# A change to a kernel

A Trainium2 kernel in raw Bass. Each change is traced through the code before it is run; then its result is given, and at the end why.

## The inputs

From the reference program:

~~~python
D_MODEL = 1024
BATCH = 1
SEQ = 256
DEPTH = 1
PLE_DIM = 256
MOBA_HEADS = 8
MOBA_HEAD_DIM = D_MODEL // 16
MOBA_WIDTH = MOBA_HEADS * MOBA_HEAD_DIM
MOBA_BLOCK = 256
MOBA_TOPK = 3
MOBA_Q_CHUNK = 64
RET_HEADS = 4
RET_HEAD_DIM = D_MODEL // 8
RET_WIDTH = RET_HEADS * RET_HEAD_DIM
RET_CHUNK = 256
MIX_WIDTH = MOBA_WIDTH + RET_WIDTH
IN_PROJ_WIDTH = 3 * MOBA_WIDTH + 4 * RET_WIDTH
SEQ_PAD_MULTIPLE = 256
D_FF = 2816
CONV_WIDTH = 3
RMS_EPS = 1e-6
GN_EPS = 1e-5
CHUNK = 64
EPS = 1e-6
ROPE_THETA = 10000.0
A_HEADS = 8
A_DK = 64
A_DV = 64
CONV_K = 4
B_HEADS = 8
B_KV_HEADS = 2
B_HD = 64
IDX_HEADS = 8
IDX_HD = 64
TOPK_MAX = 256
N_GROUPS = 4
EXPERTS_PER_GROUP = 4
N_EXPERTS = N_GROUPS * EXPERTS_PER_GROUP
TOPK_IN_GROUP = 2
D_EXPERT = 256
A_QK_W = A_HEADS * A_DK
A_V_W = A_HEADS * A_DV
B_Q_W = B_HEADS * B_HD
B_KV_W = B_KV_HEADS * B_HD
CONV_W = 2 * A_QK_W + A_V_W
D_IN = sum(n for _, n in IN_SPLITS)
_drawn_inputs = setup_inputs
def setup_inputs(seed=0):
    out = dict(first_inputs(seed))
    for name, value in second_inputs(seed + 1).items():
        if name != "x":
            out[name + "_2"] = value
    return out
def setup_inputs(seed=0):
    import zlib
    import numpy as np
    out = dict(_drawn_inputs(seed))
    spreads = {}
    factors = {'ret_norm': 3.156,
     'conv_b': 2.995,
     'ple_norm': 20.898,
     'b_gate_2': 8.0,
     'a_norm_g_2': 13.444,
     'b_router_group_2': 40.295,
     'b_router_expert_2': 20.314,
     'final_norm_g_2': 8.005,
     'norm2_g_2': 3.646}
    for name, (base, spread) in spreads.items():
        noise = np.random.default_rng([zlib.crc32(name.encode()), seed]).standard_normal(out[name].shape)
        drawn = base * np.exp(spread * noise) if base else spread * noise
        out[name] = jnp.asarray(drawn.astype(out[name].dtype))
    for name, factor in factors.items():
        out[name] = (out[name] * factor).astype(out[name].dtype)
    return out
~~~

## The kernel

This version passes the check below. Parts that the changes do not touch are left out, as marked.

~~~python
from contextlib import ExitStack
import numpy as np
import concourse.bass as bass
from concourse import mybir
from concourse.alu_op_type import AluOpType as ALU
F32 = mybir.dt.float32
F32R = mybir.dt.float32r
I32 = mybir.dt.int32
ACT = mybir.ActivationFunctionType
AX_X = mybir.AxisListType.X
P = 128
S = 256
NT = S // P
# ... lines 14 to 27 left out
RMS_EPS = 1e-6
# ... lines 29 to 78 left out
def weight_stream(a):
# ... lines 80 to 91 left out
    up, gate, down = feature_block(a["w_up"][0]), feature_block(a["w_gate"][0]), row_block(a["w_down"][0])
    for i in range(FFN_STEPS):
        for f in (4 * i, 4 * i + 2):
            qs += up[f:f + 2] + gate[f:f + 2]
# ... lines 96 to 98 left out
    qs += up[f:] + gate[f:] + ple + down[f:]
# ... lines 100 to 221 left out
    row, column = i[:, None] % CHUNK, np.arange(CHUNK)[None, :]
    near = row // 16 == column // 16
    out[:, CON["tri_c"]] = row <= column
    out[:, CON["upper_c"]] = row > column
    out[:, CON["near_c"]] = near & (row > column)
    out[:, CON["near_tc"]] = near & (row < column)
    out[:, CON["far_c"]] = ~near & (row > column)
    out[:, CON["ident_c"]] = row == column
    out[:, CON["key_limit"]] = np.where((i[:, None] < CHUNK) & (i[None, :] >= CHUNK), -1e38, 0.0)
    out[:, CON["prior"]] = N_EXPERTS - np.arange(N_EXPERTS)
    out[:, CON["chunk_ones"]] = i[:, None] // CHUNK == i[None, :] // CHUNK
    return out
def program(nc, weights, smalls, x_in, p_in, vec_in, rows, con_in, slot_in, sel_in, pos_in, out):
    ctx = ExitStack()
    with ctx:
        made = {}
        def sem(name):
            if name not in made:
                made[name] = ctx.enter_context(nc.semaphore(name))
            return made[name]
        def sb(name, cols, dt=F32):
            return ctx.enter_context(nc.sbuf_tensor(name, [P, cols], dt))
        raw = sb("raw", RING * QUARTER)
        w_hi = sb("w_hi", RING * QUARTER, F32R)
        w_lo = sb("w_lo", RING * QUARTER, F32R)
        h_at = nc.sbuf_base
        h_hi = sb("h_hi", KD * S, F32R)
        h_lo = sb("h_lo", KD * S, F32R)
        g_hi = sb("g_hi", KD * S, F32R)
        g_lo = sb("g_lo", KD * S, F32R)
        p_at = nc.sbuf_base
        p_hi = sb("p_hi", PLE_CHUNKS * S, F32R)
        p_lo = sb("p_lo", PLE_CHUNKS * S, F32R)
        sm_hi = sb("sm_hi", KD * 44, F32R)
        sm_lo = sb("sm_lo", KD * 44, F32R)
        h_hi, h_lo, g_hi, g_lo = (x[:, :].rearrange("p (k s) -> p k s", s=S) for x in (h_hi, h_lo, g_hi, g_lo))
        p_hi, p_lo = (x[:, :].rearrange("p (k s) -> p k s", s=S) for x in (p_hi, p_lo))
        x_sb = sb("x_sb", NT * D)
        x3 = x_sb[:, :].rearrange("p (t n) -> p t n", t=NT)
        tok_at = nc.sbuf_base
        tok = sb("tok", NT * D)
        tok3 = tok[:, :].rearrange("p (t n) -> p t n", t=NT)
        vec = sb("vec", VEC_N)
        row = sb("row", ROW_N)
        con = sb("con", CON_KEPT)
        stat = sb("stat", 160)
        work_at = nc.sbuf_base
        work = sb("work", ARENA)
        def carve(at, *sizes):
            got = []
            for n in sizes:
                got.append(work[:, at:at + n])
                at += n
            assert at <= ARENA, at
            return got
        roots = stat[:, 64:96].rearrange("p (t n) -> p t n", t=NT)
        agg = stat[:, 112:128].rearrange("p (g s) -> p g s", s=2)
        bank = [ctx.enter_context(nc.psum_tensor(f"bank{i}", [P, 512], F32)) for i in range(8)]
# ... lines 280 to 285 stand in the diff
            return vec[:, VEC[name].start + i:VEC[name].start + i + n]
        (moba_p, moba_pt) = carve(0, 768, 768)
        (mq, mk, mv, rq, rk, rv, rg, rg_tanh, bias, ret_s, con1, p_raw, small_raw) = carve(
            1536, 1024, 1024, 1024, 1024, 1024, 1024, 1024, 1024, HEADS * S, 768, CON_N - CON_KEPT, PLE_CHUNKS * S, KD * 44)
        dist, decay = con1[:, 0:S], con1[:, S:]
        mq, mk, rq, rk = (a.rearrange("p (f s) -> p f s", s=S) for a in (mq, mk, rq, rk))
        mv, rv, rg, rg_tanh = (a.rearrange("p (t n) -> p t n", t=NT) for a in (mv, rv, rg, rg_tanh))
        bias = bias.rearrange("p (h s) -> p h s", s=S)
        (conv, act, ple, _, norm_row) = carve(1536, 2 * 512, 2 * 512, NT * D, NT * 512, D)
        conv = conv.rearrange("p (b f s) -> p b f s", b=2, s=S)
        act = act.rearrange("p (b n) -> p b n", b=2)
        ple3 = ple.rearrange("p (t n) -> p t n", t=NT)
        gain_squares = carve(1536, NT * D)[0].rearrange("p (t n) -> p t n", t=NT)
        cos, sin = carve(ARENA - 512, S, S)
        (angle, turns) = carve(ARENA - 1024, S, S)
        (aq, ak, av, az, gates) = carve(1536, 1024, 1024, 1024, 1024, 2 * KD * S)
        aq, ak, av, gates = (a.rearrange("p (f s) -> p f s", s=S) for a in (aq, ak, av, gates))
        az = az.rearrange("p (t n) -> p t n", t=NT)
        (bq, iq, bk, ik, bv, _, index, masks) = carve(
            ATTENTION, 1024, 1024, 512, S, S, 2048, NT * S, NT * S)
        (ik_bv,) = carve(ATTENTION + 2560, 512)
        bq, iq, bk, ik = (a.rearrange("p (f s) -> p f s", s=S) for a in (bq, iq, bk, ik))
        bv = bv.rearrange("p (t n) -> p t n", t=NT)
        index, masks = (a.rearrange("p (t n) -> p t n", t=NT) for a in (index, masks))
        squares = [carve(ATTENTION + at, 512)[0] for at in (3584, 4096, 4608, 7168)]
        roots_wide = [carve(ATTENTION + at, 1024)[0].rearrange("p (t n) -> p t n", t=NT) for at in (3584, 7168)]
        def half_stream(t, g):
            got = {}
            for name, at, c in (("near", 0, CHUNK), ("near_t", 256, CHUNK), ("square", 512, CHUNK), ("pair", 768, P),
                                ("far", 1280, CHUNK), ("qk_t", 1536, CHUNK), ("m_both", 0, P), ("u", 0, CHUNK)):
                (x,) = carve(ATTENTION + 1792 * (2 * t + g) + at, 4 * c)
                got[name] = x.rearrange("p (m c) -> p m c", c=c)
            return got
        delta = [[half_stream(t, g) for g in range(2)] for t in range(NT)]
        r_sb = [carve(at, 1024)[0].rearrange("p (h c) -> p h c", c=P) for at in (ATTENTION + 7168, 0)]
        k_dec = [carve(at, 512)[0].rearrange("p (h c) -> p h c", c=HD) for at in (ATTENTION + 8448, 1024)]
        (state,) = carve(ATTENTION + 8192, S)
        v_new, o_tmp = (carve(ATTENTION + 7168 + 512 * i, 512)[0].rearrange("p (g n) -> p g n", g=2) for i in range(2))
        w_t = [carve(ATTENTION + 3584 * t + 256, 512)[0].rearrange("p (m c) -> p m c", c=P) for t in range(NT)]
        g_upper, g_tri = ([carve(ATTENTION + 3584 * t + 1792 * i + 768, 512)[0].rearrange("p (h c) -> p h c", c=CHUNK)
                           for t in range(NT)] for i in range(2))
        for of, at, name in ((g_upper, 0, "g_upper_first"), (g_tri, 4 * PLE_CHUNKS * S, "g_tri_first")):
            of[0] = nc.alloc_sbuf_tensor_at(name, [P, PLE_CHUNKS * S], F32, offset=p_at + at)[:, :].rearrange(
                "p (h c) -> p h c", c=CHUNK)
        first_decay = {"near": g_upper[0], "near_t": g_tri[0]}
        (o_squares,) = carve(ATTENTION, 1024)
        (_, _, _, _, e_act, selectors, comb, comb_t, route, slot_con, slot_route, logit_rows) = carve(0, TILES * D, TILES * D, NT * SLOTS, TILES * S, 1024, DENSE * P, NT * N_EXPERTS, S, 354, SLOT_CON_N,
                          200, S)
        def rounded(name, of, at, cols):
            return nc.alloc_sbuf_tensor_at(name, [P, cols], F32R, offset=of + 4 * at)[:, :]
        slot_hi, slot_lo = (rounded(f"slot_{n}", work_at, i * TILES * D, TILES * D) for i, n in enumerate(("hi", "lo")))
        y_hi, y_lo = (x.rearrange("p (t n) -> p t n", t=TILES) for x in (slot_hi, slot_lo))
        slot_hi, slot_lo = (x.rearrange("p (t k c) -> p k t c", t=TILES, c=P) for x in (slot_hi, slot_lo))
        one_hot = rounded("one_hot", work_at, 2 * TILES * D, NT * SLOTS).rearrange("p (t n) -> p t n", t=NT)
        one_hot_t = rounded("one_hot_t", work_at, 2 * TILES * D + NT * SLOTS, TILES * S).rearrange("p (t n) -> p t n", t=TILES)
        slot_silu, slot_act = e_act[:, 0:S], e_act[:, S:2 * S]
        spare = nc.alloc_sbuf_tensor_at("spare", [P, 4 * QUARTER], F32, offset=h_at)
# ... lines 343 to 401 left out
        def _(sp):
            for t in range(NT):
                sp.dma_start(x3[:, t, :], x_in[t * P:(t + 1) * P, :]).then_inc(sem("x_loaded"), 16)
# ... lines 405 to 462 left out
        def _(act_e):
# ... lines 464 to 489 left out
            def prepare_root():
                act_e.wait_ge(sem("constants_made"), 1)
                nc.scalar.activation(eps[:, 2:3], eps[:, 0:1], ACT.Sqrt)
            def prepare_tanh():
                nc.scalar.activation(eps[:, 3:4], eps[:, 0:1], ACT.Tanh)
            def second_squares():
                nc.scalar.activation(tok3[:, 1, :], x3[:, 1, :], ACT.Square, scale=D ** -0.5, accum_out=stat[:, 1:2])\
# ... lines 497 to 500 left out
                nc.scalar.activation(stat[:, 2:4], stat[:, 0:2], ACT.Sqrt, bias=eps[:, 0:1]).then_inc(sem("norm_rooted"), 1)
# ... lines 502 to 563 left out
            nc.scalar.activation(stat[:, 128:136], agg[:, :, 1], ACT.Sqrt, bias=eps[:, 1:2]).then_inc(sem("other_roots"), 1)
# ... lines 565 to 572 left out
            act_e.wait_ge(sem("pair_free1"), 8)
            act_e.wait_ge(sem("pair_free0"), 10)
            second_squares()
            act_e.dma_start(norm_row, rows["final_norm"].partition_broadcast(P)).then_inc(sem("norm_row_loaded"), 16)
            def conv_first(b, i, n_up, f):
                for j in range(2):
                    act_e.wait_ge(sem("root_applied"), n_up * 2 + 1)
                    nc.scalar.activation(conv[:, i, j, :], pair_u[i][0][:, j * S:(j + 1) * S], ACT.Identity,
                                         bias=fvec("conv_b", f + j), scale=fvec("conv_w", (f + j) * 3 + 2))\
                        .then_inc(sem("conv_first"), 1)
            def fvec(name, i):
                return vec[:, bass.ds(i + VEC[name].start, 1)]
            pair_u = [pair(1), pair(0)]
            def gelu(i, n_up):
                act_e.wait_ge(sem(f"pair_free{1 - i}"), n_up - i + 9 + 2 * i)
                nc.scalar.activation(pair_u[i][0][:, :], conv[:, i, :, :], ACT.Gelu_apprx_tanh).then_inc(sem("gelu_done"), 1)
            def act_hi(i, n_up):
                act_e.wait_ge(sem(f"pair_free{1 - i}"), n_up - i + 10 + 2 * i)
                nc.scalar.copy(g_hi[:, 2 * i:2 * i + 2, :], pair_u[i][1][:, :]).then_inc(sem("act_hi_done"), 1)
            def ffn_up(i, q0, base, n_up, f):
                for q in range(4):
                    hi(q0 + q + LEAD, base)
                    if q == 1:
                        conv_first(base + q0, i, n_up, f)
                gelu(i, n_up)
                act_hi(i, n_up)
            def ffn_step(base, n, f):
                ffn_up(0, 0, base, n, f)
                ffn_up(1, 4, base, n + 1, f + 2)
                for q in range(8, 12):
                    hi(q + LEAD, base)
            assert 4 * B_FFN % RING == 0 and 4 * B_FFN_LAST % RING == 0
            ffn_step(4 * B_FFN, 0, 0)
            with act_e.Fori(1, FFN_STEPS) as i:
                ffn_step(i * 12 + 4 * B_FFN, i * 2, i * 4)
            act_e.wait_ge(sem("angles_ready"), 2)
            nc.scalar.activation(cos, angle, ACT.Sin)
            nc.scalar.activation(sin, turns, ACT.Sin).then_inc(sem("rope_tables"), 1)
            ffn_up(0, 0, 4 * B_FFN_LAST, 2 * FFN_STEPS, 4 * FFN_STEPS)
            for q in range(4 * B_PLE_DOWN, 4 * B_PLE_GATE):
                hi(q + LEAD)
            norm_hi(2, "ple_norm", range(4))
            prepare_root()
            norm_hi(2, "ple_norm", range(4, KD))
            hi(4 * B_PLE_GATE + LEAD)
            act_e.wait_ge(sem("x_summed"), 4)
            second_squares()
            def ple_tanh(c, t):
                if c == 0:
                    act_e.wait_ge(sem("quarter_done"), 4 * B_PLE_GATE + 4)
                elif t == 0:
                    act_e.wait_ge(sem("tile_ready"), 2 * TILE_NORMS.index(3) + 1)
                else:
                    act_e.wait_ge(sem("quarter_done"), 4 * B_PLE_GATE + 8)
                gate = pair(22 + c)[t][:, :]
                nc.scalar.activation(gate, gate, ACT.Tanh, scale=stat[:, 26 + t:27 + t]).then_inc(sem("ple_tanh_ready"), 1)
            def gained_squares(c, t):
                act_e.wait_ge(sem("gained"), NT * c + t + 1)
                of = slice(c * 512, (c + 1) * 512)
                nc.scalar.activation(gain_squares[:, t, of], ple3[:, t, of], ACT.Square, scale=D ** -0.5,
# ... lines 633 to 643 stand in the diff
            act_e.wait_ge(sem("roots_halved"), 2)
            for t in range(NT):
                ple_tanh(0, t)
            for q in range(4, 6):
                hi(first + q)
            for t in range(NT):
                gained_squares(0, t)
# ... lines 651 to 658 stand in the diff
            ple_tanh(1, 1)
            norm_hi_tile(3, "norm1", 0, range(4))
            hi(first + 7)
            norm_hi_tile(3, "norm1", 0, range(4, KD))
            prepare_root()
            gained_squares(1, 1)
            plain_squares(1, 1)
            double_root(1)
            for q in range(8, 10):
                hi(first + q)
            norm_hi_tile(3, "norm1", 1, range(KD))
            for q in range(10, 12):
                hi(first + q)
            for t in range(NT):
                act_e.wait_ge(sem("quarter_done"), 4 * B_AZ + 4)
                nc.scalar.activation(tok3[:, t, 512:D], pair(24)[t][:, :], ACT.Tanh, scale=0.5).then_inc(sem("az_tanh_ready"), 1)
            act_e.wait_ge(sem("first_out"), NT)
            def store(b, u, dsts):
                for i, dst in enumerate(dsts):
                    act_e.wait_ge(sem("quarter_done"), 4 * b + 4)
                    nc.scalar.copy(dst, pair(u)[i][:, :]).then_inc(sem("unturned_stored"), 1)
            def conv2_first(n, dst, fs=range(4)):
                for f in fs:
                    act_e.wait_ge(sem("quarter_done"), 4 * (B_AQ + n) + f // 2 * 2 + 2)
                    nc.scalar.activation(dst[:, f, :], pair(28 + n)[f // 2][:, f % 2 * S:(f % 2 + 1) * S], ACT.Copy,
                                         scale=v("conv_w2", (4 * n + f) * 4 + 3)).then_inc(sem("conv2_first"), 1)
            def silu2(n, src, halves=(0, 1)):
                for i in halves:
                    u = 28 + n
                    act_e.wait_ge(sem(f"pair_free{u % 2}"), 2 * (u // 2) + i + 1)
                    nc.scalar.activation(pair(u)[i][:, :], src[:, 2 * i:2 * i + 2, :], ACT.Tanh, scale=0.5)\
                        .then_inc(sem("silu_tanh_ready"), 1)
            def index_relu(x):
                for odd in range(2):
                    act_e.wait_ge(sem("index_scores"), 2 * x + odd + 1)
                    nc.scalar.activation(bank[4 + odd][:, :], bank[4 + odd][:, :], ACT.Relu).then_inc(sem("index_relu"), 1)
            def gate_tanh(i):
                for f in range(4):
                    act_e.wait_ge(sem("quarter_done"), 4 * (B_GATES + i) + 4)
                    k = 4 * i + f
                    ins = nc.scalar.activation(gates[:, k, :], pair(31 + i)[f // 2][:, f % 2 * S:(f % 2 + 1) * S], ACT.Tanh,
                                               scale=0.5, bias=gate_bias[:, k:k + 1])
                    if f % 2:
                        ins.then_inc(sem(f"pair_free{(31 + i) % 2}"), 1)
            act_e.wait_ge(sem("constants_made"), 2)
            def merged_hi(f):
                act_e.wait_ge(sem("merged"), f + 1)
                nc.scalar.activation(h_hi[:, 2 * f:2 * f + 2, :], gates[:, 2 * f:2 * f + 2, :], ACT.Copy, scale=0.5)\
                    .then_inc(sem("merged_hi_done"), 1)
            def delta_stage(n, stage, t, g):
                d, first = delta[t][g], 4 + 2 * g
                def copy(dst, src):
                    nc.scalar.copy(dst, src).then_inc(sem(f"delta_scalar{g}"), 1)
                if DELTA_SCALAR[stage]:
                    act_e.wait_ge(sem(f"delta_ready{g}"), n + 1)
                if stage == "square":
                    copy(d["square"], bank_part(first, 0, CHUNK))
                elif stage == "fourth":
# ... lines 717 to 736 left out
            def root():
                act_e.wait_ge(sem("square_sums"), 1)
                act_e.wait_ge(sem("constants_made"), 3)
                sums = bank[4][:, 0:32].rearrange("p (t n) -> p t n", t=NT)
                for i in range(2):
                    of = slice(8 * i, 8 * i + 8)
                    nc.scalar.activation(roots[:, :, of], sums[:, :, of], ACT.Sqrt, scale=(float(HD), 1.0)[i],
                                         bias=root_bias[:, i:i + 1]).then_inc(sem("rooted"), 1)
                act_e.wait_ge(sem("small_made"), 2)
                nc.scalar.activation(beta_root[:, :, :], beta[:, :, :], ACT.Sqrt).then_inc(sem("rooted"), 1)
            for q in range(4 * B_IQ, 4 * B_WOUT2):
# ... lines 748 to 774 left out
                if tick == 4 * (B_PROJ - B_IQ) + 2:
                    prepare_root()
                    act_e.wait_ge(sem("other_sums"), 2)
                    nc.scalar.activation(stat[:, 96:112], stat[:, 64:80], ACT.Sqrt, scale=1.0 / HD, bias=eps[:, 0:1])\
# ... lines 779 to 825 left out
            act_e.wait_ge(sem("pair_free1"), 40)
# ... lines 827 to 894 left out
            for c in range(2):
                for t in range(NT):
                    act_e.wait_ge(sem("x_summed"), 8 + NT * c + t + 1)
                    of = slice(c * 512, (c + 1) * 512)
                    nc.scalar.activation(final_squares[:, t, of], x3[:, t, of], ACT.Square, scale=D ** -0.5,
                                         accum_out=final_stat[:, c, t:t + 1]).then_inc(sem("final_squares"), 1)
            act_e.wait_ge(sem("final_made"), 1)
            nc.scalar.activation(final_stat[:, 3, :], final_stat[:, 2, :], ACT.Sqrt).then_inc(sem("final_scalar"), 1)
# ... lines 903 to 908 left out
        def _(pe):
# ... lines 910 to 987 left out
            def turn_half(n, c):
                for k in range(4 * c, 4 * c + 4):
                    for t in range(NT):
                        ins = nc.tensor.transpose(bank[turned_bank(n, k)][:, k % 2 * S + t * P:k % 2 * S + (t + 1) * P],
                                                  x3[:, t, k * P:(k + 1) * P], ident)
# ... lines 993 to 1064 left out
            def keep_warm(to, count, x=con[:, 0:2 * P]):
                for i in range(count):
                    mm(bank[to][:, 0:x.shape[1]], x[:, 0:P], x, start=True, stop=True, skip_group_check=True)
            pe.wait_ge(sem("warm_ready"), 1)
            keep_warm(3, 11, warm)
# ... lines 1070 to 1073 left out
            keep_warm(3, 4, warm)
            spread_root(0, 2)
            keep_warm(3, 6, warm)
# ... lines 1077 to 1120 left out
            for n, (c, f) in enumerate(WOUT_ORDER):
                if f == 0:
                    await_pair(7 + c)
                if n == 3:
                    pe.wait_ge(sem("constants_loaded"), 16 * N_CONSTANT_LOADS)
                    keep_warm(5, 6)
# ... lines 1127 to 1142 left out
                    first_quarter(base + q0, norm, pair(1 - i)[0][:, 0:S])
                for f in range(0 if norm is None else 1, 4):
                    if norm is not None and f == 3:
                        spread_root(norm, 4)
                    feature_quarter(base + q0 + f, q0 + f, pair(1 - i)[f // 2][:, f % 2 * S:(f % 2 + 1) * S])
            def down_block(base, q0, n_up, start, stop, count=4):
                for k in range(count):
                    if k % 2 == 0:
                        pe.wait_ge(sem("act_lo_done"), n_up + k // 2 + 1)
                    row_quarter(base + q0 + k, q0 + k, bank[4:8], (g_hi, g_lo), k, start and k == 0,
                                stop and k == count - 1)
            def ffn_step(base, n, start):
                up_block(base, 0, 0, n + 8, 1 if start else None)
                up_block(base, 4, 1, n + 10)
                if start:
                    pe.wait_ge(sem("root_row_ready"), 2)
                down_block(base, 8, n, start, False)
            ffn_step(4 * B_FFN, 0, True)
            with pe.Fori(1, FFN_STEPS) as i:
                ffn_step(i * 12 + 4 * B_FFN, i * 2, False)
            n = 2 * FFN_STEPS
            up_block(4 * B_FFN_LAST, 0, 0, n + 8)
            pe.wait_ge(sem("pair_free0"), n + 10)
            pe.wait_ge(sem("p_split"), 2)
            q = 4 * B_PLE_DOWN
            for t in range(NT):
                if t == 1:
                    pe.wait_ge(sem("act_lo_done"), n + 1)
                for k in range(2):
                    await_quarter(q + k)
                    for c in range(2):
                        ins = three(bank[2 * t + c][:, :], [x[:, c * 512:(c + 1) * 512] for x in quarter(q + k)],
                                    [x[:, k, t * P:(t + 1) * P] for x in (p_hi, p_lo)], k == 0, k == 1, False)
                    if t == 1:
                        ins.then_inc(sem("quarter_done"), 1)
            pe.wait_ge(sem("act_lo_done"), n + 1)
            for c in range(2):
                for k in range(2):
                    await_quarter(q + 2 + k)
                    for t in range(NT):
                        ins = three(bank[4 + 2 * t + c][:, :], [x[:, c * 512:(c + 1) * 512] for x in quarter(q + 2 + k)],
                                    [x[:, k, t * P:(t + 1) * P] for x in (g_hi, g_lo)], False, k == 1, False)
                    if c:
                        ins.then_inc(sem("quarter_done"), 1)
                        if k == 0:
                            pe.wait_ge(sem("x_summed"), NT)
                            turn_half(2, 0)
                if c == 0:
                    ins.then_inc(sem("down_half_done"), 1)
            def turn_last(f):
                if f == 1:
                    pe.wait_ge(sem("x_summed"), 2 * NT)
                    turn_half(2, 1)
            token_project(B_PLE_GATE, 22, norm=2, beside=turn_last)
            await_pair(23)
            for t in range(NT):
                for f in range(4):
# ... lines 1200 to 1212 stand in the diff
            pe.wait_ge(sem("constants_loaded"), 16 * N_CONSTANT_LOADS)
            def small_project(norm, at, n, done, small_rows):
                for k in range(KD):
                    pe.wait_ge(sem("h_lo_done"), KD * norm + max(k + 1, 2))
                    c = slice(at + k * n, at + (k + 1) * n)
                    ins = three(bank[4][0:n, 0:S], (sm_hi[:, c], sm_lo[:, c]), [x[:, k, :] for x in (h_hi, h_lo)],
                                k == 0, k == KD - 1, True)
                ins.then_inc(sem("small_rows_ready"), 1)
                pe.wait_ge(sem("small_rows_stored"), 1 + (norm == 4))
                for t in range(NT):
                    ins = nc.tensor.transpose(bank[4][:, t * n:(t + 1) * n], small_rows[0:n, t * P:(t + 1) * P],
                                              ident[0:n, 0:n])
                ins.then_inc(sem(done), 1)
            small_project(3, 0, 24, "small_ready", small_rows)
            def rotate(r):
                src = (iq[:, 0:2, :], iq[:, 2:4, :], ik[:, 0:1, :], bk[:, :, :], bq[:, 0:2, :], bq[:, 2:4, :])[r]
                pe.wait_ge(sem("unturned_stored"), 2 * (r // 2) + 2)
                if r == 0:
                    pe.wait_ge(sem("small_stored"), 1)
                if r >= 2:
                    pe.wait_ge(sem("rope_added"), 2 * (r - 2) + 2)
                n = S if r == 2 else 512
                mm(bank[6 + r % 2][:, 0:n], con[:, CON["rotate"]], src, start=True, stop=True)\
                    .then_inc(sem("rotated"), 1)
            def index_scores(x):
                t, keys = (0, P) if x == 0 else (1, S)
                heads = range(8) if x == 0 else range(4 * (x - 1), 4 * x)
                if x == 0:
                    pe.wait_ge(sem("rope_added"), 6)
                for odd in (0, 1):
                    if x:
                        pe.wait_ge(sem("index_added"), ((0, 0), (4, 8), (10, 12))[x][odd])
                    for j, h in enumerate(heads[odd::2]):
                        at = HD * odd
                        ins = mm(bank[4 + odd][:, j * keys:(j + 1) * keys], iq[at:at + HD, h // 2, t * P:(t + 1) * P],
                                 ik[at:at + HD, 0, 0:keys], start=True, stop=True)
                    ins.then_inc(sem("index_scores"), 1)
            def kv_project(b, u):
                await_pair(u)
                for f in range(3):
                    second_beside(4 * (b - B_IQ) + f)
                    feature_quarter(4 * b + f, 4 * b + f, pair(u)[f // 2][:, f % 2 * S:(f % 2 + 1) * S])
                q = 4 * b + 3
                second_beside(4 * (b - B_IQ) + 3)
                await_quarter(q)
                w = [x.rearrange("p (k c) -> p k c", c=P) for x in quarter(q)]
                for t in range(NT):
                    for k in range(KD):
                        ins = three(pair(u)[1][:, S + t * P:S + (t + 1) * P], [x[:, k, :] for x in w],
                                    [x[:, k, t * P:(t + 1) * P] for x in (h_hi, h_lo)], k == 0, k == KD - 1, False)
                ins.then_inc(sem("quarter_done"), 1)
            def second_beside(tick):
                if tick == 4:
                    decay_sums()
                if tick == 5:
                    delta_decay(0, 0)
                if tick == 6:
# ... lines 1270 to 1470 left out
            for i in range(2):
                for f in range(4):
                    q = 4 * (B_PROJ + i) + f
                    second_beside(q - 4 * B_IQ)
                    if i == 1 and f == 0:
                        keep_warm(4, 4)
                        pe.wait_ge(sem("o_gated"), NT)
                        mix_turn(0)
                        keep_warm(7, 6)
# ... lines 1480 to 1501 left out
            def first_expert():
# ... lines 1503 to 1510 left out
                def gate(f, ks):
                    await_quarter(q + f)
                    return half_quarter(q + f, q + f, pair(1)[0][:, f * S:(f + 1) * S], ks, 4)
                gate(0, range(4))
# ... lines 1515 to 1517 left out
                gate(0, range(4, KD)).then_inc(sem("quarter_done"), 1)
# ... lines 1519 to 1523 left out
                gate(1, range(KD)).then_inc(sem("quarter_done"), 1)
# ... lines 1525 to 1561 left out
            pe.wait_ge(sem("pair_free1"), 42)
# ... lines 1563 to 1677 left out
        def _(dve):
            V = nc.vector
            chain = [0]
            def link(ins):
                chain[0] += 1
                ins.then_inc(sem("vector_link"), 1)
                dve.wait_ge(sem("vector_link"), chain[0])
            def rsqrt(y, root, v_, done=None, count=1):
                link(V.reciprocal(y, root))
                link(V.tensor_tensor(root, y, y, ALU.mult))
                link(V.scalar_tensor_tensor(root, root, -0.5, v_, ALU.mult, ALU.mult))
                ins = V.scalar_tensor_tensor(y, root, 1.5, y, ALU.add, ALU.mult)
                if done:
                    ins.then_inc(sem(done), 1)
                    dve.wait_ge(sem(done), count)
                else:
                    link(ins)
            def rsqrt_in(y, root, v_, last=None):
                link(V.reciprocal(y, root))
                link(V.tensor_tensor(v_, v_, y, ALU.mult))
                link(V.scalar_tensor_tensor(v_, v_, -0.5, y, ALU.mult, ALU.mult))
                link(V.scalar_tensor_tensor(y if last is None else last, v_, 1.5, y, ALU.add, ALU.mult))
            def norm(n=None):
                V.tensor_tensor_reduce(tok3[:, 0, :], x3[:, 0, :], x3[:, 0, :], 1.0 / D, 0.0, ALU.mult, ALU.add,
# ... lines 1702 to 1705 left out
                link(V.tensor_scalar(stat[:, 6:8], stat[:, 0:2], RMS_EPS, None, ALU.add))
                dve.wait_ge(sem("norm_rooted"), norm.count)
                rsqrt(stat[:, 4:6], stat[:, 2:4], stat[:, 6:8])
                if n is not None:
                    for t in range(NT):
                        V.tensor_scalar(tok3[:, t, :], x3[:, t, :], stat[:, 4 + t:5 + t], None, ALU.mult)\
# ... lines 1712 to 1771 left out
            V.memset(eps[:, 0:1], RMS_EPS)
# ... lines 1773 to 1791 left out
            V.memset(root_bias[:, 0:1], HD * 4 * RMS_EPS)
            V.memset(root_bias[:, 1:2], 4 * RMS_EPS).then_inc(sem("constants_made"), 1)
# ... lines 1794 to 1841 left out
            rsqrt_in(stat[:, 136:144], stat[:, 128:136], bank[4][:, 0:8])
# ... lines 1843 to 1854 left out
            def add_pair(done, u, c):
                for t in range(NT):
                    dve.wait_ge(sem("quarter_done"), done)
                    V.tensor_tensor(x3[:, t, c * 512:(c + 1) * 512], pair(u)[t][:, :], x3[:, t, c * 512:(c + 1) * 512],
# ... lines 1859 to 1862 left out
            dve.wait_ge(sem("pair_free1"), 8)
# ... lines 1864 to 1877 left out
                    for j in range(2):
                        if back == 1:
                            dve.wait_ge(sem("conv_first"), n_up * 2 + 2)
                        c, u = conv[:, i, j, back:S], pair_u[i][0][:, j * S:(j + 1) * S - back]
                        ins = V.scalar_tensor_tensor(c, u, fvec("conv_w", (f + j) * 3 + 2 - back), c, ALU.mult, ALU.add)
                        if back == 1:
                            ins.then_inc(sem("conv_step"), 1)
                ins.then_inc(sem(f"pair_free{1 - i}"), 1)
                dve.wait_ge(sem("gelu_done"), n_up + 1)
                x = act[:, i, :].rearrange("p (f s) -> p f s", s=S)
                V.tensor_tensor(x, u_, root_rows, ALU.mult).then_inc(sem("root_applied"), 1)
                dve.wait_ge(sem("root_applied"), n_up * 2 + 2)
                dve.wait_ge(sem("quarter_done"), b + 4)
                V.tensor_tensor(pair_u[i][1][:, :], act[:, i, :], pair_u[i][1][:, :], ALU.mult)\
                    .then_inc(sem(f"pair_free{1 - i}"), 1)
                dve.wait_ge(sem("act_hi_done"), n_up + 1)
                V.tensor_tensor(g_lo[:, 2 * i:2 * i + 2, :], pair_u[i][1][:, :].rearrange("p (f s) -> p f s", s=S),
                                g_hi[:, 2 * i:2 * i + 2, :].bitcast(F32), ALU.subtract).then_inc(sem("act_lo_done"), 1)
            b = 4 * B_FFN
            ffn_up(b, 0, 0, 0)
            ffn_up(b + 4, 1, 1, 2)
            dve.wait_ge(sem("positions_loaded"), 16)
            link(V.tensor_copy(angle, turns.bitcast(I32)))
            link(V.tensor_scalar(angle, angle, v("inv_freq"), None, ALU.mult))
            for dst, shift in ((sin, 0.0), (cos, 0.25)):
                link(V.tensor_scalar(dst, angle, 1 / (2 * np.pi), shift, ALU.mult, ALU.add))
                link(V.tensor_scalar(dst, dst, ROUND, -ROUND, ALU.add, ALU.add))
            for dst, whole, shift in ((turns, sin, 0.0), (angle, cos, np.pi / 2)):
                link(V.scalar_tensor_tensor(dst, whole, -TWO_PI[0], angle, ALU.mult, ALU.add))
                link(V.scalar_tensor_tensor(dst, whole, -TWO_PI[1], dst, ALU.mult, ALU.add))
                link(V.scalar_tensor_tensor(dst, whole, -TWO_PI[2], dst, ALU.mult, ALU.add))
                if shift:
                    link(V.tensor_scalar(dst, dst, shift, None, ALU.add))
                V.tensor_scalar(dst, dst, 3.1415925, -3.1415925, ALU.min, ALU.max).then_inc(sem("angles_ready"), 1)
            with dve.Fori(1, FFN_STEPS) as i:
                ffn_up(i * 12 + b, 0, i * 2, i * 4)
                ffn_up(i * 12 + (b + 4), 1, i * 2 + 1, i * 4 + 2)
            ffn_up(4 * B_FFN_LAST, 0, 2 * FFN_STEPS, 4 * FFN_STEPS)
            for t in range(NT):
                for c in range(2):
                    dve.wait_ge(sem("quarter_done"), 4 * B_PLE_DOWN + 2)
                    V.tensor_copy(ple3[:, t, c * 512:(c + 1) * 512], bank[2 * t + c][:, :])\
                        .then_inc(sem(f"pair_free{t}"), 1)
            for c in range(2):
                if c == 0:
                    dve.wait_ge(sem("down_half_done"), 1)
                else:
                    dve.wait_ge(sem("quarter_done"), 4 * B_PLE_DOWN + 4)
                for t in range(NT):
                    part = x3[:, t, c * 512:(c + 1) * 512]
                    V.tensor_tensor(part, bank[4 + 2 * t + c][:, :], part, ALU.add).then_inc(sem("x_summed"), 1)
                norm_lo(2, "ple_norm", range(4 * c, 4 * c + 4))
            dve.wait_ge(sem("x_summed"), 4)
            norm()
            V.tensor_scalar(stat[:, 26:28], stat[:, 4:6], 0.5, None, ALU.mult).then_inc(sem("roots_halved"), 1)
            def ple_add(c, t, between=lambda: None):
                of = slice(c * 512, (c + 1) * 512)
                gate = pair(22 + c)[t][:, :]
# ... lines 1936 to 1954 stand in the diff
                ple_add(0, t)
            ple_add(1, 0)
            double_norm(0)
            ple_add(1, 1, lambda: norm_lo_tile(3, "norm1", 0, range(4)))
            norm_lo_tile(3, "norm1", 0, range(4, KD))
            double_norm(1)
            norm_lo_tile(3, "norm1", 1, range(KD))
            for t in range(NT):
                V.tensor_scalar(x3[:, t, :], ple3[:, t, :], tile_stat[:, t, 11:12], None, ALU.mult).then_inc(sem("first_out"), 1)
            for t in range(NT):
                dve.wait_ge(sem("first_out"), NT)
                dve.wait_ge(sem("az_tanh_ready"), t + 1)
                V.scalar_tensor_tensor(az[:, t, :], tok3[:, t, 512:D], 1.0, pair(24)[t][:, :], ALU.add, ALU.mult)\
                    .then_inc(sem("pair_free0"), 1)
            def spread(column, n):
                return column.unsqueeze(2).broadcast_to([column.shape[0], column.shape[1], n])
            def each_of(a, n):
                return a.unsqueeze(1).broadcast_to([a.shape[0], n, a.shape[1]])
            def store_small_rows(i, n, small_rows):
                dve.wait_ge(sem("small_rows_ready"), i)
                V.tensor_copy(small_rows[0:n, :], bank[4][0:n, 0:S]).then_inc(sem("small_rows_stored"), 1)
            store_small_rows(1, 24, small_rows)
            dve.wait_ge(sem("small_ready"), 1)
            V.tensor_copy(small_tok, bank[4][:, 0:NT * 24].rearrange("p (t n) -> p t n", t=NT))\
                .then_inc(sem("small_stored"), 1)
            dve.wait_ge(sem("small_stored"), 1)
            V.tensor_scalar(index_w, small_tok[:, :, 16:24], HEADS ** -0.5 * HD ** -0.5, None, ALU.mult)\
                .then_inc(sem("index_w_ready"), 1)
            link(V.tensor_tensor(soft_a, small_tok[:, :, 8:16], each_of(row[:, ROW["dt_bias"]], NT), ALU.add))
            V.scalar_tensor_tensor(soft_b, soft_a, -1.0, soft_a, ALU.mult, ALU.min).then_inc(sem("small_made"), 1)
            dve.wait_ge(sem("soft_made"), 2)
            V.tensor_scalar(beta, beta, 0.5, 0.5, ALU.mult, ALU.add).then_inc(sem("small_made"), 1)
            link(V.scalar_tensor_tensor(decay_g, soft_a, 0.0, soft_b, ALU.max, ALU.add))
            link(V.tensor_scalar(decay_g, decay_g, -1.0, None, ALU.mult))
            V.tensor_tensor(decay_g, decay_g, each_of(rate[:, :], NT), ALU.mult).then_inc(sem("small_made"), 1)
            def rope(r):
                x = (iq[:, 0:2, :], iq[:, 2:4, :], ik[:, 0:1, :], bk[:, :, :], bq[:, 0:2, :], bq[:, 2:4, :])[r]
                n = x.shape[1]
                dve.wait_ge(sem("rotated"), r + 1)
                u = 25 + r // 2
                plain = pair(u)[(0, 1, 1, 0, 0, 1)[r]][:, 0:n * S].rearrange("p (f s) -> p f s", s=S)
                turned = bank[6 + r % 2][:, 0:n * S].rearrange("p (f s) -> p f s", s=S)
                V.tensor_tensor(turned, turned, each_of(sin, n), ALU.mult).then_inc(sem("rope_added"), 1)
                V.tensor_tensor(x, plain, each_of(cos, n), ALU.mult).then_inc(sem(f"pair_free{u % 2}"), 1)
                dve.wait_ge(sem("rope_added"), 2 * r + 1)
                dve.wait_ge(sem(f"pair_free{u % 2}"), 2 * (u // 2) + r % 2 + 1)
                V.tensor_tensor(x, x, turned, ALU.add).then_inc(sem("rope_added"), 1)
            def conv2(n, dst, halves=(0, 1)):
                u = 28 + n
                for half in halves:
                    dve.wait_ge(sem("conv2_first"), 4 * n + (2 * half + 2 if n == 2 else 4))
                    for back in (1, 2, 3):
                        for f in (2 * half, 2 * half + 1):
                            if back > 1:
                                dve.wait_ge(sem("conv2_step"), 8 * n + 4 * half + 2 * (back - 2) + f % 2 + 1)
                            c = dst[:, f, back:S]
                            src = pair(u)[half][:, f % 2 * S:(f % 2 + 1) * S - back]
# ... lines 2012 to 2252 left out
            link(V.tensor_scalar(o_sums, stat[:, 64:80], 1.0 / HD, RMS_EPS, ALU.mult, ALU.add))
# ... lines 2254 to 2257 left out
            rsqrt_in(stat[:, 80:96], stat[:, 96:112], o_sums, o_roots)
# ... lines 2259 to 2280 left out
            dve.wait_ge(sem("pair_free1"), 40)
# ... lines 2282 to 2285 left out
            for t in range(NT):
                V.tensor_scalar(tok3[:, t, :], x3[:, t, :], stat[:, 4 + t:5 + t], None, ALU.mult).then_inc(sem("x_normed"), 1)
# ... lines 2288 to 2440 left out
            for t in range(NT):
                for c in range(2):
                    dve.wait_ge(sem("quarter_done"), N_QUARTERS)
                    part = x3[:, t, c * 512:(c + 1) * 512]
# ... lines 2445 to 2457 left out
            def final_add(t, c):
                dve.wait_ge(sem("scattered"), NT * c + t + 1)
                part = x3[:, t, c * 512:(c + 1) * 512]
                V.tensor_tensor(part, (bank[0], bank[6], bank[7], bank[1])[2 * t + c][:, :], part, ALU.add)\
                    .then_inc(sem("x_summed"), 1)
            def final_gain(t, c):
                dve.wait_ge(sem("x_summed"), 8 + NT * c + t + 1)
                of = slice(c * 512, (c + 1) * 512)
                return V.tensor_tensor(tok3[:, t, of], x3[:, t, of], norm_row2[:, of], ALU.mult)
# ... lines 2467 to 2475 left out
            V.scalar_tensor_tensor(final_stat[:, 2, :], final_stat[:, 0, :], RMS_EPS, final_stat[:, 1, :], ALU.add, ALU.add)\
# ... lines 2477 to 2479 left out
            rsqrt(final_stat[:, 4, :], final_stat[:, 3, :], final_stat[:, 2, :], "final_made", 2)
# ... lines 2481 to 2513 left out
~~~

## The check

Each version is built for the chip and then run in the instruction-level simulator with its race detector on. The run must end, and the outputs must be finite and agree with the reference within bounds. A version can fail by a data race, a semaphore race, a deadlock, NaN or inf, wrong values, a read of memory that it has not written, or a refusal by the build. The simulator fills memory that was never written with NaN and refuses most reads of bytes that still belong to an earlier tile.

## Change 1, to the kernel above

~~~diff
--- before.py
+++ after.py
@@ -280,6 +280,8 @@
         ident = con[:, CON["ident"]]
         final_stat = stat[:, 32:42].rearrange("p (n t) -> p n t", t=NT)
         tile_stat = stat[:, 32:64].rearrange("p (t n) -> p t n", t=NT)
+        def tile_sums(t):
+            return bank[4 + 2 * t][:, 0:2]
         def tile_bank(t, k):
             return bank[4 + 2 * t + k // 4][:, k % 4 * P:(k % 4 + 1) * P]
         def v(name, i=0, n=1):
@@ -633,11 +635,12 @@
                                      accum_out=tile_stat[:, t, 2 + c:3 + c]).then_inc(sem("tile_squares"), 1)
             def plain_squares(c, t):
                 of = slice(c * 512, (c + 1) * 512)
+                act_e.wait_ge(sem("ple_summed"), NT * c + t + 1)
                 nc.scalar.activation(tok3[:, t, of], pair(22 + c)[t][:, :], ACT.Square, scale=D ** -0.5,
                                      accum_out=tile_stat[:, t, c:c + 1]).then_inc(sem(f"pair_free{c}"), 1)
             def double_root(t):
                 act_e.wait_ge(sem("tile_summed"), t + 1)
-                nc.scalar.activation(tile_stat[:, t, 8:10], tile_stat[:, t, 4:6], ACT.Sqrt).then_inc(sem("tile_rooted"), 1)
+                nc.scalar.activation(tile_stat[:, t, 8:10], tile_sums(t), ACT.Sqrt).then_inc(sem("tile_rooted"), 1)
             first = 4 * B_PLE_GATE + LEAD
             for q in range(1, 4):
                 hi(first + q)
@@ -651,8 +654,8 @@
                 plain_squares(0, t)
             ple_tanh(1, 0)
             prepare_root()
+            plain_squares(1, 0)
             gained_squares(1, 0)
-            plain_squares(1, 0)
             hi(first + 6)
             double_root(0)
             prepare_tanh()
@@ -1200,13 +1203,15 @@
                     ins = token_half(4 * (B_PLE_GATE + 1) + f, 23, f, t)
                 if t == 0:
                     ins.then_inc(sem("tile_ready"), 1)
-            keep_warm(7, 8)
+            keep_warm(7, 3)
             norm_turn_tile(3, 0)
+            keep_warm(7, 5)
             await_pair(24)
             for f in range(4):
                 pe.wait_ge(sem("first_h_lo"), KD * TILE_NORMS.index(3) + 2 * f + 2)
                 token_half(4 * B_AZ + f, 24, f, 0)
             norm_turn_tile(3, 1)
+            keep_warm(4, 5)
             for f in range(4):
                 pe.wait_ge(sem("h_lo_done"), KD * 3 + 2 * f + 2)
                 token_half(4 * B_AZ + f, 24, f, 1)
@@ -1936,19 +1941,21 @@
                 dve.wait_ge(sem("ple_tanh_ready"), NT * c + t + 1)
                 link(V.scalar_tensor_tensor(gate, gate, 1.0, ple3[:, t, of], ALU.add, ALU.mult))
                 between()
-                link(V.scalar_tensor_tensor(gate, gate, 0.5, x3[:, t, of], ALU.mult, ALU.add))
+                V.scalar_tensor_tensor(gate, gate, 0.5, x3[:, t, of], ALU.mult, ALU.add).then_inc(sem("ple_summed"), 1)
+                dve.wait_ge(sem("ple_summed"), NT * c + t + 1)
                 V.tensor_tensor(ple3[:, t, of], gate, norm_row[:, of], ALU.mult).then_inc(sem("gained"), 1)
             def double_norm(t):
                 x = tile_stat[:, t, :]
+                sums = tile_sums(t)
                 for c in range(2):
                     dve.wait_ge(sem(f"pair_free{c}"), 22 + t + 1)
-                link(V.scalar_tensor_tensor(x[:, 5:6], x[:, 0:1], RMS_EPS, x[:, 1:2], ALU.add, ALU.add))
+                link(V.scalar_tensor_tensor(sums[:, 1:2], x[:, 0:1], RMS_EPS, x[:, 1:2], ALU.add, ALU.add))
                 dve.wait_ge(sem("tile_squares"), NT + t + 1)
                 link(V.tensor_tensor(x[:, 6:7], x[:, 2:3], x[:, 3:4], ALU.add))
-                V.scalar_tensor_tensor(x[:, 4:5], x[:, 5:6], RMS_EPS, x[:, 6:7], ALU.mult, ALU.add)\
+                V.scalar_tensor_tensor(sums[:, 0:1], sums[:, 1:2], RMS_EPS, x[:, 6:7], ALU.mult, ALU.add)\
                     .then_inc(sem("tile_summed"), 1)
                 dve.wait_ge(sem("tile_rooted"), t + 1)
-                rsqrt(x[:, 10:12], x[:, 8:10], x[:, 4:6])
+                rsqrt_in(x[:, 4:6], x[:, 8:10], sums, x[:, 10:12])
                 V.tensor_scalar(tok3[:, t, :], ple3[:, t, :], x[:, 10:11], None, ALU.mult).then_inc(sem("x_normed"), 1)
             dve.wait_ge(sem("norm_row_loaded"), 16)
             for t in range(NT):
~~~

### Trace

1. Hunks in order.
 - `tile_sums(t)`: new name for `bank[4 + 2 * t][:, 0:2]`, so bank 4 for t=0 and bank 6 for t=1.
 - `plain_squares` gains a wait on the new semaphore `ple_summed`. `double_root` reads `tile_sums(t)` instead of `tile_stat[:, t, 4:6]`.
 - `plain_squares(1, 0)` moves ahead of `gained_squares(1, 0)` on ScalarE.
 - PE: `keep_warm(7, 8)` becomes `keep_warm(7, 3)`, with `keep_warm(7, 5)` after `norm_turn_tile(3, 0)`. `keep_warm(4, 5)` is new after `norm_turn_tile(3, 1)`.
 - VectorE: the second instruction of `ple_add` increments `ple_summed` instead of being linked. `double_norm` puts its sums in PSUM and uses `rsqrt_in` with columns 4:6 as scratch and 10:12 as result.

2. Count of `ple_summed`. VectorE calls `ple_add` in the order (0,0), (0,1), (1,0), (1,1), one increment each, giving 1, 2, 3, 4. The waits ask `NT * c + t + 1` = 1, 2, 3, 4. One engine increments, always by 1. `dve.wait_ge(sem("ple_summed"), ...)` replaces the link, so the next instruction's read of `gate` still follows its write. `chain[0]` drops by one per call, and later waits follow the Python count. The count holds.

3. Are the new PSUM operands legal for VectorE? In `double_norm`, `sums[:, 1:2]` is written from SBUF inputs only. `sums[:, 0:1]` takes `sums[:, 1:2]` (PSUM) and `x[:, 6:7]` (SBUF). In `rsqrt_in(x[:, 4:6], x[:, 8:10], sums, x[:, 10:12])` the reciprocal is SBUF to SBUF, and the three others each take `sums` and the SBUF `y`. The Trainium skill's PSUM page allows one PSUM tensor input per VectorE instruction and 4-byte writes. Both hold.

4. Is the value unchanged? Old: y = 1/root, then (-0.5·y·y·v + 1.5)·y. New: v·y, then times -0.5·y, then (that + 1.5)·y into columns 10:12. It is the same expression. Columns 0 and 1 of `sums` are both written before `double_root` reads them, through the link and `tile_summed`. The consumers of columns 10 and 11 are unchanged. `y` in columns 4:6 meets no ScalarE accumulator, since those go to columns 0 to 3.

5. Who else holds banks 4 and 6 when the sums are written? The printed `x_summed` adds on banks 4 to 7 are earlier on VectorE and linked through semaphores. ScalarE's `norm_hi(2, ...)` precedes `plain_squares` on its queue, and VectorE waits `pair_free{c}` at 23 + t before the first write. `norm_turn_tile(3, t)` overwrites banks 4 + 2t and 5 + 2t. Its body is left out, but it transposes the normalised tile that `x_normed` announces, and that instruction comes after the linked last step of `rsqrt_in`. Sums are dead by then. `double_root` reads them between `tile_summed` and `tile_rooted`, and VectorE waits on the latter before touching them again. These bytes are ordered.

6. Warm-up matmuls. `keep_warm(7, 5)` writes bank 7 columns 0:256 before `norm_turn_tile(3, 1)` uses banks 6 and 7. `double_norm(1)` touches bank 6, while these matmuls are on 7, a different bank. `keep_warm(4, 5)` overwrites `tile_bank(0, 0)` and `tile_bank(0, 1)`. Just before, at f=3, the PE waited `first_h_lo` at base + 8, all eight low parts of tile 0. A low part is formed from the bank minus the high part, so both readers of bank 4 are through. The later `small_project` writes bank 4 from the same PE in order with `start`. ScalarE and VectorE are then on tile 1's banks 6 and 7. Nothing is found here.

7. Moved order on ScalarE. Old sequence for (1,0): `gained_squares(1, 0)` waits `gained` at 3, then `plain_squares(1, 0)` reads `pair(23)[0]`. `gained` is incremented by VectorE's `V.tensor_tensor(ple3[:, t, of], gate, norm_row[:, of], ALU.mult)`, the last VectorE reader of that bank. The old order therefore kept ScalarE's read after VectorE's.

8. New sequence: `act_e.wait_ge(sem("ple_summed"), 3)`, then the Square reads `pair(23)[0][:, :]`, all 512 columns of one bank. On VectorE, after `ple_summed` reaches 3, the wait passes at the same count and the `tensor_tensor` reads the same 512 columns. Does anything order these two reads? VectorE waits on nothing from ScalarE between them, and ScalarE waits for `gained` only afterwards. No line orders them. Both are released by one increment.

9. Do two reads matter? By bytes no, as neither writes. By bank yes: the PSUM page states that any two engines on one bank and quadrant collide, ScalarE read with VectorE read included, with wrong data and an error. Both span all 128 partitions, so all four quadrants coincide. In the passing code, VectorE's `conv` steps wait `conv_first` at `n_up * 2 + 2`, both ScalarE reads of the shared bank, even for j=0, where the data need only the first. That is consistent with keeping reads of one bank apart.

10. Do the other calls have the same gap? `plain_squares(0, t)` follows `gained_squares(0, t)`, waiting `gained` at 1 and 2. `plain_squares(1, 1)` follows `gained_squares(1, 1)`, at 4. Both are ordered, so only (1,0) is exposed.

11. Timing of (1,0). ScalarE has `prepare_root()` between `ple_tanh(1, 0)` and the Square, while VectorE runs two 512-column instructions. ScalarE may arrive a little late, but VectorE's third read is still likely to be in flight. An order-based detector needs no overlap at all.

12. Freed pair. `pair_free1` from `plain_squares(1, 0)` no longer implies VectorE's read is over. The bank pair's reuse needs the count from (1,1) too, and that follows `gained` at 4. `double_norm(0)` still waits `tile_squares` at 3, reached by (0,0), (0,1), (1,0). Both close.

13. Weighing. Arithmetic, counts, operand rules and the new sums in banks 4 and 6 hold. The one fault is the unordered ScalarE and VectorE reads of `pair(23)[0]`, a PSUM bank conflict. The remaining doubt is whether the detector reports two reads of one bank. The forecast is a data race of the bank-conflict kind.

Verdict before the run: it fails with a data race (chance of passing: 36 in 100).

### Result

The version failed with a data race.

~~~text
PsumBankConflict: PSUM bank conflict (core 0): Activation READ(bank2) and the earlier DVE READ(bank2) both use PSUM bank 2, partitions 0-31, and nothing orders them: the earlier instruction is DVE instruction #312 and engine Activation is only synchronized with DVE instructions through #311.
Prior Instruction I-8167 : DVE TensorTensor wait:S[ple_summed]>=3 out=[dt.float32@work_set+4096:[[18688, 128], [1, 512]]] in=[dt.float32@bank2_set:[[512, 128], [1, 512]], dt.float32@work_set+7168:[[18688, 128], [1, 512]]] op=AluOpType.mult  update:S[gained]++1
Current Instruction I-961 : ACT Activation wait:S[ple_summed]>=3 out=[dt.float32@tok_set+512:[[2048, 128], [1, 512]], dt.float32@stat_set+33:[[160, 128], [1, 1]]] in=[dt.float32@bank2_set:[[512, 128], [1, 512]], 0, 0.03125, 0] func=ActivationFunctionType.Square  update:S[pair_free1]++1
~~~

## Trying a fix

Steps 8 and 9 found this: bank2 is `pair(23)[0]`, I-8167 the gain multiply and I-961 the Square of `plain_squares(1, 0)`, both released by `ple_summed` at 3. DVE #312 stays unordered because Activation knows only #311. A wait on `gained` supplies the order and keeps the moved call.

~~~diff
--- before.py
+++ after.py
@@ -636,5 +636,5 @@
             def plain_squares(c, t):
                 of = slice(c * 512, (c + 1) * 512)
-                act_e.wait_ge(sem("ple_summed"), NT * c + t + 1)
+                act_e.wait_ge(sem("gained"), NT * c + t + 1)
                 nc.scalar.activation(tok3[:, t, of], pair(22 + c)[t][:, :], ACT.Square, scale=D ** -0.5,
                                      accum_out=tile_stat[:, t, c:c + 1]).then_inc(sem(f"pair_free{c}"), 1)
~~~

`gained` rises once per `ple_add` on one engine, so the waits at 1 to 4 place every Square after VectorE's last read of its bank. No wait cycle appears: that multiply waits for nothing from the Square, and VectorE still counts `ple_summed` itself. The remaining risk is a hidden fault around the new sums in banks 4 and 6 or the moved warm-up matmuls, since `norm_turn_tile` is left out. A pass is likely. Chance of passing: 88 in 100.

The patched version passed the check.

The pass confirms that `gained` at 3 supplies the missing order; the patched version was not run on a chip. The patch cures the fault. It gives up the overlap of the two reads of bank 2 and ScalarE's use of `ple_summed`, which now serves VectorE alone, but keeps the moved call and the PSUM sums. For the other three calls the new wait repeats one that `gained_squares` already made.

## Why change 1 failed

The deciding rule is in the message and in the Trainium skill's "PSUM — Partial Sum Buffer": two engines on one bank and quadrant collide, two reads included, with error 1004 and mostly wrong data for the readers. Before the change, the wait of `gained_squares(1, 0)` stood ahead of the Square and kept it behind VectorE's read. In the failing version a chip would be harmed whenever the reads overlap, and no line prevents that. That overlap was not run on a chip.

The trace in hindsight. The forecast before the first run was right, and steps 7 and 8 decided it.

The result settles step 13's doubt: the detector does report two reads of one bank. Step 10's other three calls stand, each behind `gained` at 1, 2 or 4. Step 12's remark on `pair_free1` applies to the failing version; in the patched version the count from (1,0) again implies that VectorE's read is over.

Step 5 rested on the left-out body of `norm_turn_tile`, and step 6 on the left-out code that forms the high and low parts. The patched version keeps the PSUM sums and all three changed or new `keep_warm` calls, and its pass supports both steps.

Step 11's timing is an estimate, not run. It leaves out the table switch that the Sqrt of `prepare_root()` may need after the Tanh, which could bring the Square in after VectorE's read has ended, so its "still likely to be in flight" is unsupported.

To carry over. When a read of a PSUM bank is moved earlier and given a new semaphore, check that every access by the other engine to the same bank and quadrant, reads included, is ordered either before the moved read or after it. Waiting for the write of the data is not enough when that engine reads the bank again.
